# A change to a kernel

A Trainium2 kernel in raw Bass. Each change is traced through the code before it is run; then its result is given, and at the end why.

## The inputs

From the reference program:

~~~python
D_MODEL = 1024
BATCH = 1
SEQ = 256
DEPTH = 2
HG_HEADS = 4
HG_DK = 128
HG_DV = 128
HG_F = HG_HEADS * HG_DK
HG_V = HG_HEADS * HG_DV
HG_CHUNK = 64
SB_HEADS = 8
SB_DH = 64
SB_W = SB_HEADS * SB_DH
SB_BLOCK = 128
PEER_HEADS = 8
PEER_NKEYS = 128
PEER_N = PEER_NKEYS * PEER_NKEYS
PEER_DKEY = 128
PEER_TOPK = 16
PEER_TOK_BLOCK = 16
DN_ALPHA = (2.0 * DEPTH) ** 0.25
DN_BETA = (8.0 * DEPTH) ** -0.25
LN_EPS = 1e-5
RMS_EPS = 1e-6
IN_SIZES = (HG_F, HG_F, HG_V, HG_V, SB_W, SB_W, SB_W, D_MODEL, D_MODEL)
IN_WIDTH = sum(IN_SIZES)
IN_SPLITS = tuple(int(s) for s in np.cumsum(IN_SIZES)[:-1])
GRID_W = 64
CTX_LEN = 256
N_MIXERS = 2
N_HEADS = 16
N_KV_HEADS = 4
HEAD_DIM = D_MODEL // N_HEADS
GROUP = N_HEADS // N_KV_HEADS
Q_DIM = N_HEADS * HEAD_DIM
KV_DIM = N_KV_HEADS * HEAD_DIM
WINDOW = 128
BLOCK = 128
ROPE_THETA = 10000.0
ROPE_QUARTER = HEAD_DIM // 4
CONV_WIDTH = 3
D_FF = 2816
N_MOD = 9
NEG_INF = -1e30
HALF_STEP = 0.5
_drawn_inputs = setup_inputs
def setup_inputs(seed=0):
    out = dict(first_inputs(seed))
    for name, value in second_inputs(seed + 1).items():
        if name != "x":
            out[name + "_2"] = value
    return out
def setup_inputs(seed=0):
    import zlib
    import numpy as np
    out = dict(_drawn_inputs(seed))
    spreads = {}
    factors = {'b_ada': 4.563, 'lb_logits': 8.0, 'hg_norm_g': 32.316, 'attn_sink_2': 8.0}
    for name, (base, spread) in spreads.items():
        noise = np.random.default_rng([zlib.crc32(name.encode()), seed]).standard_normal(out[name].shape)
        drawn = base * np.exp(spread * noise) if base else spread * noise
        out[name] = jnp.asarray(drawn.astype(out[name].dtype))
    for name, factor in factors.items():
        out[name] = (out[name] * factor).astype(out[name].dtype)
    return out
~~~

## The kernel

This version passes the check below. Parts that the changes do not touch are left out, as marked.

~~~python
import math
from contextlib import ExitStack
import numpy as np
import concourse.bass as bass
from concourse import mybir
F32 = mybir.dt.float32
U32 = mybir.dt.uint32
F32R = mybir.dt.float32r
ALU = mybir.AluOpType
ACT = mybir.ActivationFunctionType
AX_X = mybir.AxisListType.X
P = 128
D = 1024
KC = D // P
SEQ = 256
TT = SEQ // P
# ... lines 17 to 20 left out
HG_HEADS = 4
SB_HEADS = 8
SB_DH = 64
PEER_HEADS = 8
TOPK = 16
# ... lines 26 to 35 left out
QUARTER = 1024
# ... lines 37 to 43 stand in the diff
V_C, V_C2, V_CCTX, V_BADA = 0, 8, 16, 24
V_BMOD = 0
# ... lines 46 to 49 left out
class Signal:
    def __init__(self, sem):
        self.sem = sem
        self.base = 0
    def at(self, k):
        return self.base + k
class Steps:
    def __init__(self, eng, count):
        self.eng, self.count, self.n = eng, count, count.base
    def tick(self, ins):
        ins.then_inc(self.count.sem, 1)
        self.n += 1
        self.count.base = self.n
    def wait(self):
        self.eng.wait_ge(self.count.sem, self.n)
    def link(self, ins):
        self.tick(ins)
        self.wait()
    def loop(self, turns, per_turn, body):
        start = self.n
        with self.eng.Fori(0, turns) as i:
            self.n = start + i * per_turn
            body(i)
        self.n = self.count.base = start + turns * per_turn
# ... lines 74 to 96 left out
    def __init__(self, name, n, chunks, cols, source, split, first, index, last, run, off):
        self.name, self.n, self.each, self.cols, self.last = name, n, chunks, cols, last
        self.source, self.split, self.first, self.index = source, split, first, index
        self.run, self.off = run, off
# ... lines 101 to 111 left out
    def __init__(self, order, landed_before):
        self.order, self.landed_before, self.tiles = order, landed_before, 0
class WeightStream:
    SLOTS = 4
    def __init__(self, raw, hi, lo, whole, landed, hi_made, lo_made, used, whole_used):
        self.raw, self.hi, self.lo, self.whole = raw, hi, lo, whole
        self.landed, self.hi_made, self.lo_made = landed, hi_made, lo_made
        self.used, self.whole_used = used, whole_used
        self.groups = []
        self.now = 0
        self.order = []
        self.held_by = []
        self.latest = [None] * self.SLOTS
        self.issued = 0
    def add(self, name, n, chunks, cols, source, split=True, last=None, deep=False):
        first = len(self.order)
# ... lines 128 to 152 left out
    def group(self, after=0):
        at = self.now + after
# ... lines 155 to 171 left out
        at = g.starts(t, 2 * half)
        cols = slice((c0 - at) * g.cols, (c1 - at) * g.cols)
# ... lines 174 to 178 left out
        slot, _ = g.place(t, j, turn)
# ... lines 180 to 228 left out
        before = self.groups[self.groups.index(g) - 1]
# ... lines 230 to 241 left out
        g, t, slot, _ = tile
# ... lines 243 to 268 left out
        first, step = cols.start // 512, cols.step // 512
# ... lines 270 to 280 left out
        unit, at = 2 * t + c0 // 4, c0 % 4
# ... lines 282 to 287 left out
def _build(nc, ctx, a, out):
    def sb(name, shape, dt=F32):
        return ctx.enter_context(nc.sbuf_tensor(name, shape, dt))
    def signal(name):
        return Signal(ctx.enter_context(nc.semaphore(name)))
# ... lines 293 to 299 left out
    y_tok = sb("y_tok", [P, TT, D])
# ... lines 301 to 303 left out
    columns_in = sb("columns", [P, COLUMNS])
    vcol = columns_in[:, 0:4 * P].rearrange("p (g n) -> p g n", g=4)
# ... lines 306 to 315 stand in the diff
    scol = sb("scol", [P, KC])
    bcol = sb("bcol", [P, KC])
# ... lines 318 to 321 left out
    rows = sb("rows", [P, 3, D])
    context_kT = sb("context_kT", [P, 4, SEQ])
    context_v = sb("context_v", [P, TT, NKV * HD])
    ps = ctx.enter_context(nc.psum_tensor("ps", [P, 4, 1024], F32))
    arena, parts, side, first_home = None, None, None, None
# ... lines 327 to 329 left out
    def begin_parts(name, size, dt=F32R, side_size=0):
        nonlocal parts, side, first_home
        inner.close()
        side, first_home = None, None
        if side_size:
            side = inner.enter_context(nc.sbuf_tensor(f"side_{name}", [P, side_size], F32))
# ... lines 336 to 338 left out
        if size:
            parts = inner.enter_context(nc.sbuf_tensor(f"parts_{name}", [P, size], dt))
    def begin_stretch(name, arena_size, parts_size, side_size=0):
        nonlocal arena
        inner.close()
        outer.close()
        arena = outer.enter_context(nc.sbuf_tensor(f"arena_{name}", [P, arena_size], F32))
        begin_parts(name, parts_size, F32R, side_size)
    def carve(*shapes, of=None):
        whole = arena if of is None else of
        at, out_ = 0, []
# ... lines 350 to 364 left out
    unit_free = [signal(f"unit_free_{u}") for u in range(2)]
    vec_step = signal("vec_step")
# ... lines 367 to 370 left out
    late_loaded = signal("late_loaded")
    stored = signal("stored")
    pe_done = signal("pe_done")
    vec_ready = signal("vec_ready")
    act_ready = signal("act_ready")
# ... lines 376 to 380 left out
    cols_ready = signal("cols_ready")
# ... lines 382 to 388 left out
    sb_scored = signal("stick_scores_made")
# ... lines 390 to 396 stand in the diff
    keys_copied = signal("keys_copied")
# ... lines 398 to 451 left out
    weights = WeightStream(raw, w_hi, w_lo, w_whole, halves_landed, hi_made, lo_made, used, whole_used)
# ... lines 453 to 489 left out
        at = MOD_BESIDE * l
# ... lines 491 to 509 left out
    with nc.Block(no_gpsimd_drain=True) as block:
# ... lines 511 to 517 left out
        def _(act):
            act.wait_ge(columns_loaded.sem, 16)
            act.wait_ge(vec_ready.sem, vec_ready.at(1))
# ... lines 521 to 523 left out
        @block.vector
# ... lines 525 to 530 stand in the diff
            v.link(dve.tensor_tensor(lbcol[:, 1, 0, :], vcol[:, 3, V_LB:V_LB + 4],
                                     vcol[:, 3, V_LB + 4:V_LB + 8], ALU.subtract))
            for u in range(2):
                dve.memset(stat[:, u:u + 1], 0.0).then_inc(unit_free[u].sem, 1)
# ... lines 535 to 583 left out
    def project_features(pe, t, bank, x_parts, j=None, turn=None, arrive=None, chunk_arrives=None):
# ... lines 585 to 637 left out
    def project_tokens(pe, t, place, x_parts, arrive=None, chunk_arrives=None):
# ... lines 639 to 679 left out
    def strip_products(pe, unit, start, part, chunks, columns=cond, opens=True):
        for c in range(chunks):
            k = start + c
            at = STRIP * (k % STRIPS)
            mm = pe.matmul(ps[at:at + STRIP, unit, 0:512], columns[:, k, :], part[:, c, :],
                           start=opens and k < STRIPS, stop=k >= KC - STRIPS,
                           skip_group_check=True)
        return mm
    def ada_modulation(l):
        n = ADA_FIRST
        dst, bias = adacol[:, l, :], vcol[:, 0, V_BADA + 48 * l:V_BADA + 48 * (l + 1)]
# ... lines 691 to 693 left out
        with nc.Block(no_gpsimd_drain=True) as block:
# ... lines 695 to 701 stand in the diff
            @block.tensor
# ... lines 703 to 751 left out
    def first_features(scale, shift, full):
        def register(block):
# ... lines 754 to 767 left out
            def _(dve):
# ... lines 769 to 771 left out
                for pair in range(KC // 2):
# ... lines 773 to 775 left out
                    dve.tensor_tensor(hT_lo[:, at, :], full[:, at, :], hT_hi[:, at, :].bitcast(F32),
                                      ALU.subtract).then_inc(pair_split.sem, 1)
# ... lines 778 to 789 left out
    def piece_of(chunk):
        return next(n for n, at in enumerate(PIECES) if chunk < at.stop)
# ... lines 792 to 798 stand in the diff
        with nc.Block(no_gpsimd_drain=True) as block:
            fetching(block, experts, heads)
            @block.tensor
            def _(pe):
                for t in range(TT):
# ... lines 804 to 807 left out
                    mm.then_inc(pe_done.sem, 1)
            @block.scalar
            def _(act):
                s_ = Steps(act, act_step)
# ... lines 812 to 827 left out
            def _(dve):
                dve.scalar_tensor_tensor(out=scol[:], in0=scale, scalar=1.0, in1=gain,
                                         op0=ALU.add, op1=ALU.mult).then_inc(cols_ready.sem, 1)
# ... lines 831 to 833 left out
                dve.reciprocal(stat[:, 4:6], stat[:, 2:4]).then_inc(vec_ready.sem, 1)
# ... lines 835 to 841 left out
    def broadcast_row(pe, column, unit):
        for c in range(KC):
# ... lines 844 to 854 stand in the diff
                sp.wait_ge(pair_split.sem, pair_split.base)
            beside.load_first(sp, w("w_ada", l))
# ... lines 857 to 870 left out
        def _(act):
            for t in range(n):
                split_ahead(act=act, tile=(t, t % 2, t // 2))
                if t == 1:
                    product_wait(act, t)
                    act.activation(sg.rearrange("p h t -> p (h t)"), ps[:, t % 2, :], ACT.Sigmoid)
                    act.activation(km.rearrange("p h t -> p (h t)"), ps[:, t % 2, :],
                                   ACT.Sigmoid, scale=-1.0).then_inc(unit_free[t % 2].sem, 1)
# ... lines 879 to 883 left out
                elif t == 5:
# ... lines 885 to 890 stand in the diff
                unit_wait(dve, 1, 1)
# ... lines 892 to 894 left out
                for h in range(HG_HEADS):
# ... lines 896 to 909 stand in the diff
                    scale_gates()
                if t == 4:
                    dve.wait_ge(forget_logged.sem, forget_logged.at(1))
# ... lines 913 to 926 stand in the diff
                    dve.tensor_copy(dst, ps[:, t % 2, :]).then_inc(unit_free[t % 2].sem, 1)
# ... lines 928 to 932 left out
# ... lines 933 to 947 stand in the diff
                    at = slice(64 * n, 64 * n + 64)
# ... lines 949 to 965 stand in the diff
            if g:
                pe.wait_ge(sb_kept.sem, sb_kept.at(g))
            for n in range(2):
                h = 2 * g + n
                dst = self.summed[64 * n:64 * n + 64, :]
                pe.matmul(dst, self.vb[:, 0, h * 64:(h + 1) * 64], self.S[:, n, 0:SEQ],
                          start=True, stop=False, skip_group_check=True)
# ... lines 973 to 998 stand in the diff
            v.link(dve.tensor_copy(hi, self.summed))
# ... lines 1000 to 1012 stand in the diff
            act.activation(g, ps[:, (t + 1) % 2, :], ACT.Sigmoid).then_inc(unit_free[(t + 1) % 2].sem, 1)
# ... lines 1014 to 1019 stand in the diff
                beside.feed(sp)
            @block.tensor
            def _(pe):
                issued = [0]
# ... lines 1024 to 1060 stand in the diff
                        b = h * TT + t
                        dst = ps[:, 1, t * 512 + h * P:t * 512 + (h + 1) * P]
                        mm = pe.matmul(dst, scores[:, b * P:(b + 1) * P], ia[:, t, h * P:(h + 1) * P],
                                       start=True, stop=(t == 0))
                        if t == 1:
# ... lines 1066 to 1072 stand in the diff
                    for h in range(HG_HEADS):
# ... lines 1074 to 1076 left out
                    mm.then_inc(pe_done.sem, 1)
                if pair == 3:
                    pe.wait_ge(sb_kept.sem, sb_kept.at(stick.GROUPS))
                    beside.turn_rows(pe)
# ... lines 1081 to 1097 stand in the diff
            @block.vector
            def _(dve):
# ... lines 1100 to 1153 stand in the diff
                dve.wait_ge(outputs_kept.sem, outputs_kept.at(1))
# ... lines 1155 to 1157 left out
                dve.tensor_scalar(stat[:, 0:8], stat[:, 0:8], 1.0 / P, RMS_EPS, ALU.mult, ALU.add) \
                   .then_inc(vec_ready.sem, 1)
                v.link(dve.tensor_tensor(o_flat, o_flat, ga.rearrange("p t n -> p (t n)"), ALU.mult))
                dve.wait_ge(act_ready.sem, act_ready.at(2 + NL))
                v.link(dve.reciprocal(stat[:, 16:24], stat[:, 8:16]))
                o_heads = o_flat.rearrange("p (b e) -> p b e", e=P)
# ... lines 1164 to 1170 stand in the diff
                        gain = vcol[:, 3, V_HGG + 4 * l + h:V_HGG + 4 * l + h + 1]
                        src = ps[:, 0, h * SEQ:(h + 1) * SEQ]
# ... lines 1173 to 1179 left out
                    if part == 0:
                        v.wait()
# ... lines 1182 to 1306 left out
        for signal_ in (merged, merged_rounded, merged_split):
# ... lines 1308 to 1423 left out
        for signal_ in (pair_turned, pair_modulated, pair_split):
# ... lines 1425 to 1430 left out
        first = at + (2 * l + k) * KC
# ... lines 1432 to 1502 left out
        def __init__(self, conditions, targets):
            self.conditions, self.targets = conditions, targets
            self.tiles = sum(n for n, _, _, _ in targets)
            self.wide = side[:, 0:2 * STRIP * KC].rearrange("p (c n) -> p c n", c=KC)
            self.row = side[:, 2 * STRIP * KC:2 * STRIP * KC + 512]
            self.turned = ps[:, 3, 512 + SEQ:512 + SEQ + 4 * STRIP].rearrange("p (b n) -> p b n", n=STRIP)
            assert self.tiles * conditions <= STRIP
        def spread(self, dve, v):
            v.link(dve.memset(self.wide, 0.0))
            v.tick(dve.tensor_copy(self.wide[:, :, self.HOME:self.HOME + self.conditions],
                                   cond[:, :, 0:self.conditions]))
# ... lines 1514 to 1516 left out
        def halves(self, pe, first, last):
            for n in range(first, min(last, 2 * self.tiles)):
                tile, half = n // 2, n % 2
                at = self.HOME - self.conditions * tile
                columns = self.wide[:, :, at:at + STRIP]
                if tile == 0:
                    if half == 0:
                        pe.wait_ge(first_beside.sem, first_beside.at(16))
                    start = half * KC // 2
                    strip_products(pe, 3, start, self.first_tile[:, start:start + KC // 2, :], KC // 2,
                                   columns, True)
                    continue
                t = tile - 1
                if half == 0:
                    self.sections = weights.sections(pe, t, t % 2, t // 2)
                start, chunks, (part,) = next(self.sections)
                mm = strip_products(pe, 3, start, part, chunks, columns, False)
                weights.section_done(mm)
# ... lines 1535 to 1616 left out
        tiles, mod_tensor, mod_scalar = modulation_programs(
            l, rows[:, 0, :].rearrange("k (u n) -> k u n", u=2))
# ... lines 1619 to 1737 left out
        def __init__(self, l, hf_tok, index, gate, grow, acts, small):
            self.hf_tok, self.index, self.gate, self.grow, self.acts = hf_tok, index, gate, grow, acts
            self.y = hf_tok
            self.tile = ps[:, EXPERT_UNIT, :]
            self.own_last = l > 0
            self.last_tile = ps[:, EXPERT_UNIT + 1, :] if self.own_last else self.tile
            self.tables = [a[name].rearrange("l n d -> (l n) d") for name in ("peer_u", "peer_v")]
            self.cell = small[:, 32:48]
            self.done, self.fetched = 0, 0
            self.helped = HEADS // 2 if l else HEADS - 6
            self.cells = small[:, 48:80].rearrange("p (s k) -> p s k", s=2)
            self.diagonals = parts[:, 0:2 * SHARED * P].rearrange("p (s r n) -> p s r n", s=2, r=SHARED)
# ... lines 1750 to 1796 left out
        def use(self, dve, head, first, last, turn=0):
# ... lines 1798 to 1889 left out
    def fetching(block, experts, heads, rows_ahead=0):
# ... lines 1891 to 1894 left out
    def renew(dve, v, t):
        v.link(dve.tensor_tensor(x_tok[:, t, :], y_tok[:, t, :], rows[:, 1, :], ALU.mult))
        v.link(dve.tensor_tensor(x_tok[:, t, :], x_tok[:, t, :], rows[:, 2, :], ALU.add))
    def close_layer(block, l, experts):
        last = l == DEPTH - 1
        first, heads = experts.done, HEADS - experts.done
# ... lines 1901 to 2401 left out
        sums = stat[:, 32:40].rearrange("p (t g) -> p t g", g=4)[:, :, 0:parts_y]
# ... lines 2403 to 2412 left out
        cols = slice(g * width, (g + 1) * width)
# ... lines 2414 to 2548 left out
    def token_out(block, name, h, ready=None):
# ... lines 2550 to 2627 left out
        at = V_NG + (l * 6 + k) * KC
# ... lines 2629 to 2637 left out
    def ffn(block, name, parts_y, l, k, gain, closing=None):
# ... lines 2639 to 2659 left out
        at = V_CW + k * KC + c
# ... lines 2661 to 2743 left out
        arrive, row_kept = entry(block)
# ... lines 2745 to 2833 left out
        for signal_ in (conv_tapped, conv_mixed, conv_rounded):
# ... lines 2835 to 2855 left out
    def rotate(dve, v, t, heads, out_, src, cos, sin, tmp, halves=(0, 1)):
# ... lines 2857 to 2942 left out
        arrive, row_kept = entry(block)
# ... lines 2944 to 2997 left out
        for signal_ in (heads_rotated, heads_turned, heads_copied):
# ... lines 2999 to 3002 left out
    def window_attention(block, qkT, rot, rotate_late, kzT, vx, vz, s, pT, band, sink, less_sink):
# ... lines 3004 to 3039 left out
            def values(k):
                i, t = divmod(k, 2)
                pe.wait_ge(copied.sem, copied.at(2 * k + 2))
                if k in (8, 12):
                    pe.wait_ge(cols_ready.sem, cols_ready.at(k // 4 - 1))
                if k == 4:
                    pe.wait_ge(heads_copied.sem, heads_copied.at(TT))
                kv = i // 2
                at = i % 4 * SEQ + t * P
                for c in range(4):
                    v = (vx if c < 2 else vz)[:, c % 2, kv * HD:(kv + 1) * HD]
                    for e in range(2):
                        mm = pe.matmul(ps[64 * e:64 * e + 64, 3, at:at + P], v, pT[:, k % 2, e, c, :],
                                       start=(c == 0), stop=(c == 3), skip_group_check=True)
                mm.then_inc(summed.sem, 1)
# ... lines 3055 to 3153 left out
        for signal_ in (scored, peaked, expd, sink_expd, summed):
            signal_.base += STAGES
        queries_scaled.base += 1
        for signal_ in (heads_rotated, heads_turned, heads_copied):
            signal_.base += TT
        cols_ready.base += KC // 2
        def ready(pe, pair):
            pe.wait_ge(cols_ready.sem, features + pair + 1)
        return ready
    ada_modulation(0)
    for l in range(DEPTH):
# ... lines 3165 to 3171 stand in the diff
            oa_hi, oa_lo, ob_hi, ob_lo = carve((4, SEQ), (4, SEQ), (4, SEQ), (4, SEQ), of=parts)
# ... lines 3173 to 3179 stand in the diff
            if l == 0:
                beside = SideModulation(1, [own, (ADA_FIRST, 0, adacol[:, 1, 0:at].unsqueeze(2),
                                                  vcol[:, 0, V_BADA + 48:V_BADA + 48 + at])])
            else:
# ... lines 3184 to 3200 stand in the diff
        pqT = rest[:, 0:2048].rearrange("p (h t) -> p h t", h=PEER_HEADS)
        keys = rest[:, 2048:3072].rearrange("p (h t) -> p h t", h=PEER_HEADS)
# ... lines 3203 to 3239 left out
    scores, qk, rot, vx, qkT, cos, sin, tmp, band, sink, less_sink, pT = carve(
# ... lines 3241 to 3248 left out
        finish(block, left)
# ... lines 3250 to 3257 stand in the diff
    ang = np.stack([(tok // grid_w).astype(np.float32)[:, None] * freq,
# ... lines 3259 to 3262 left out
    keys = tok.reshape(TT, P)[::-1]
# ... lines 3264 to 3272 stand in the diff
    }
# ... lines 3274 to 3292 left out
    rows = np.zeros((4, P, P), np.float32)
    def put(g, at, name, part=slice(None)):
# ... lines 3295 to 3313 left out
        np.tile(np.arange(TOPK, dtype=np.float32), (P, 1)),
# ... lines 3315 to 3333 left out
~~~

## The check

Each version is built for the chip and then run in the instruction-level simulator with its race detector on. The run must end, and the outputs must be finite and agree with the reference within bounds. A version can fail by a data race, a semaphore race, a deadlock, NaN or inf, wrong values, a read of memory that it has not written, or a refusal by the build. The simulator fills memory that was never written with NaN and refuses most reads of bytes that still belong to an earlier tile. The race detector takes semaphore waits and drains, with what follows from them, as order. Queue order serves between TensorE's matmuls and transposes, except in the row-tile case below; on another engine it does not order a compute instruction's write after an earlier compute instruction's read, whatever the distance. It also counts as data races, when nothing orders them, two engines on one PSUM bank and 32-partition quadrant, reads included; two matmuls from different row tiles of one tiling mode into one bank and quadrant; and two Pool instructions in which different Q7 cores both read or both write the same 16 partitions, the cores being counted from each operand's start partition. A wait on an engine's compute instruction covers its earlier compute instructions. Most reads of SBUF or PSUM bytes last written under another tensor's name are refused, padding included.

## Change 1, to the kernel above

~~~diff
--- before.py
+++ after.py
@@ -37,7 +37,8 @@
 ADA_FIRST = 4
 BESIDE_MIXERS = (12, 10)
 MOD_BESIDE = 2
-LEVELS = (64, 32, 16, 8, 4, 2, 1)
+LEVELS = (16, 8, 4, 2, 1, 64, 32)
+FINE = 5
 STRIP = 32
 CANDS = TOPK + (TOPK - 1) * 8
 STRIPS = P // STRIP
@@ -306,10 +307,14 @@
     ident = columns_in[:, 4 * P:5 * P]
     iota16 = columns_in[:, 5 * P:5 * P + TOPK]
     strip_sum = columns_in[:, 5 * P + TOPK:COLUMNS]
-    tri = sb("tri", [P, P])
+    less_tri = sb("less_tri", [P, P])
     before_neg = sb("before_neg", [P, P])
+    less_ones = sb("less_ones", [P, P])
+    mask_parts = sb("mask_parts", [P, 2, P], F32R)
     ones = sb("ones", [P, P])
-    level_mask = sb("level_mask", [P, len(LEVELS) + 1, P], U32)
+    level_mask = sb("level_mask", [P, P + (FINE + 1) * STRIP], U32)
+    coarse_mask = level_mask[:, 0:P]
+    fine_mask = level_mask[:, P:].rearrange("p (n q) -> p n q", q=STRIP)
     cond = sb("cond", [P, KC, STRIP])
     adacol = sb("adacol", [P, DEPTH, 48])
     modcol = sb("modcol", [P, DEPTH, 72, 2])
@@ -390,7 +395,6 @@
     sb_logged = signal("stick_logs_made")
     sb_lost = signal("stick_losses_made")
     sb_summed = signal("stick_losses_summed")
-    sb_left = signal("stick_rest_made")
     sb_weighed = signal("stick_weights_made")
     sb_valued = signal("stick_values_summed")
     sb_kept = signal("stick_values_kept")
@@ -525,6 +529,7 @@
         def _(dve):
             v = Steps(dve, vec_step)
             v.tick(dve.memset(ones[:], 1.0))
+            v.tick(dve.memset(less_ones[:], -1.0))
             dve.memset(cond[:], 0.0).then_inc(vec_ready.sem, 1)
             dve.wait_ge(columns_loaded.sem, 16)
             v.tick(dve.memset(lbcol[:, 0, 0, :], 0.0))
@@ -695,7 +700,8 @@
             @block.sync
             def _(sp):
                 weights.feed(sp)
-                for dst, src in ((tri, "k_tri"), (before_neg, "k_before_neg"), (level_mask, "k_levels")):
+                for dst, src in ((less_tri, "k_less_tri"), (before_neg, "k_before_neg"),
+                                 (level_mask, "k_levels")):
                     sp.dma_start(dst[:], a[src]).then_inc(late_loaded.sem, 16)
                 sp.dma_start(z_tok[:], a["ctx_2"][0].rearrange("(t p) d -> p t d", p=P)) \
                   .then_inc(late_loaded.sem, 16)
@@ -792,7 +798,7 @@
     def keep_busy(pe, n, to=None):
         to = ps[:, 0, 0:256] if to is None else to
         for _ in range(n):
-            pe.matmul(to, ident[:], level_mask[:, 0:2, :].rearrange("p g n -> p (g n)").bitcast(F32),
+            pe.matmul(to, ident[:], level_mask[:, 0:2 * P].bitcast(F32),
                       start=True, stop=True)
     def context_norm(scale, shift, gain, full, experts, heads):
         normed = y_tok
@@ -844,11 +850,12 @@
             mm = pe.matmul(ps[:, unit, c * P:(c + 1) * P], column(c).to_broadcast([P, P]), ident[:],
                            start=True, stop=True)
         return mm
-    def input_projection(block, l, qa, sg, km, ia, ga, qb, kb, vb, B, cleared, beside, arrive):
+    def input_projection(block, l, qa, sg, km, ia, ga, qb, kb, vb, B, E, cleared, beside, arrive):
         weights.begin(f"in{l}")
-        flat = {4: qa, 2: qb, 3: kb}
+        flat = {4: qa, 3: kb}
         tokens = {0: ia, 6: vb}
         n = 7
+        assert math.frexp(SB_DH)[0] == 0.5 and math.frexp(SB_DH)[1] % 2
         @block.sync
         def _(sp):
             if l:
@@ -885,6 +892,8 @@
                     product_wait(act, t)
                     act.activation(ga.rearrange("p t n -> p (t n)"), ps[:, t % 2, :],
                                    ACT.Sigmoid).then_inc(act_ready.sem, 1)
+            act.wait_ge(cols_ready.sem, cols_ready.at(1))
+            act.activation(E, E, ACT.Exp).then_inc(act_ready.sem, 1)
         @block.vector
         def _(dve):
             def scale_gates():
@@ -896,14 +905,16 @@
                     ins = dve.tensor_scalar(sg[:, h, :], sg[:, h, :], lbcol[:, l, 1, h:h + 1],
                                             lbcol[:, l, 0, h:h + 1], ALU.mult, ALU.add)
                 ins.then_inc(forget_scaled.sem, 1)
+            v = Steps(dve, vec_step)
             if l:
-                renew(dve, Steps(dve, vec_step), 1)
+                renew(dve, v, 1)
             for t in range(n):
                 split_ahead(dve=dve, tile=(t, t % 2, t // 2))
+                if t < 2:
+                    for ap in cleared[3 * t:3 * t + 3]:
+                        dve.memset(ap, 0.0)
                 if t == 0:
-                    for ap in cleared:
-                        dve.memset(ap, 0.0)
-                    beside.spread(dve, Steps(dve, vec_step))
+                    beside.spread(dve, v)
                 if t == 1:
                     continue
                 if t == 2:
@@ -913,14 +924,24 @@
                     for h in range(HG_HEADS):
                         for m in range(TT):
                             b = h * TT + m
-                            dve.tensor_tensor_scan(
+                            v.tick(dve.tensor_tensor_scan(
                                 B[:, b * P:(b + 1) * P], ones[:], sg[:, h, m * P:(m + 1) * P], 0.0,
-                                ALU.mult, ALU.add)
+                                ALU.mult, ALU.add))
+                if t == 5 and l == 0:
+                    dve.wait_ge(late_loaded.sem, 16 * 4)
+                    dve.tensor_copy(mask_parts[:, 0, :], ident)
+                    dve.tensor_copy(mask_parts[:, 1, :], before_neg[:])
+                if t == 5:
+                    level_gaps(dve, v, B, E, 0)
                 product_wait(dve, t)
                 if t == 5:
                     dve.wait_ge(act_ready.sem, act_ready.at(1))
                     g = ga.rearrange("p t n -> p (t n)")
                     dve.tensor_tensor(g, ps[:, t % 2, :], g, ALU.mult) \
+                       .then_inc(unit_free[t % 2].sem, 1)
+                elif t == 2:
+                    dve.tensor_scalar(qb.rearrange("p h t -> p (h t)"), ps[:, t % 2, :],
+                                      1.0 / math.sqrt(SB_DH), None, ALU.mult) \
                        .then_inc(unit_free[t % 2].sem, 1)
                 else:
                     dst = flat.get(t, tokens.get(t)).rearrange("p h t -> p (h t)")
@@ -933,15 +954,15 @@
     class StickBreaking:
         GROUPS = SB_HEADS // 2
         WIDTH = SEQ + P
-        def __init__(self, qb, kb, vb, obT, Y, L, S):
+        def __init__(self, qb, kb, vb, obT, L, S):
             self.qb, self.kb, self.vb, self.obT = qb, kb, vb, obT
-            self.Y, self.L, self.S = Y, L, S
+            self.L, self.S = L, S
             self.bank = [ps[:, 2, n * 512:n * 512 + self.WIDTH] for n in range(2)]
             self.banks = ps[:, 2, :].rearrange("p (h n) -> p h n", h=2)[:, :, 0:self.WIDTH]
             self.summed = ps[:, 3, 512:512 + SEQ]
         def scores(self, pe, g):
             if g:
-                pe.wait_ge(sb_left.sem, sb_left.at(g))
+                pe.wait_ge(sb_weighed.sem, sb_weighed.at(g))
             for keys, queries, cols in ((slice(0, P), slice(0, SEQ), slice(0, SEQ)),
                                         (slice(P, SEQ), slice(P, SEQ), slice(SEQ, self.WIDTH))):
                 for n in range(2):
@@ -949,17 +970,19 @@
                     pe.matmul(self.bank[n][:, cols], self.kb[at, g, keys], self.qb[at, g, queries],
                               start=cols.start == 0, stop=False, skip_group_check=True)
             for n in range(2):
-                for cols in (slice(0, P), slice(SEQ, self.WIDTH)):
-                    mm = pe.matmul(self.bank[n][:, cols], ident[:], before_neg[:],
-                                   start=False, stop=True, skip_group_check=True)
+                edges = self.bank[n].rearrange("p (k s) -> p k s", s=P)[:, 0:3:2, :]
+                mm = pe.matmul(edges, mask_parts[:, 0, :], mask_parts[:, 1, :].unsqueeze(1).to_broadcast([P, 2, P]), start=False, stop=False, skip_group_check=True)
             mm.then_inc(sb_scored.sem, 1)
         def sums(self, pe, g):
             pe.wait_ge(sb_lost.sem, sb_lost.at(g + 1))
             for n in range(2):
                 u, L = self.bank[n], self.L
-                pe.matmul(u[:, 0:SEQ], tri[:], L[:, n, 0:SEQ], start=True, stop=False)
-                pe.matmul(u[:, P:SEQ], ones[:], L[:, n, SEQ:], start=False, stop=True)
-                mm = pe.matmul(u[:, SEQ:], tri[:], L[:, n, SEQ:], start=True, stop=True)
+                pe.matmul(u[:, 0:SEQ], less_tri[:], L[:, n, 0:SEQ],
+                          start=False, stop=False, skip_group_check=True)
+                pe.matmul(u[:, P:SEQ], less_ones[:], L[:, n, SEQ:],
+                          start=False, stop=True, skip_group_check=True)
+                mm = pe.matmul(u[:, SEQ:], less_tri[:], L[:, n, SEQ:],
+                               start=False, stop=True, skip_group_check=True)
             mm.then_inc(sb_summed.sem, 1)
         def values(self, pe, g):
             pe.wait_ge(sb_weighed.sem, sb_weighed.at(g + 1))
@@ -973,26 +996,19 @@
                 mm = pe.matmul(dst[:, P:SEQ], self.vb[:, 1, h * 64:(h + 1) * 64], self.S[:, n, SEQ:],
                                start=False, stop=True, skip_group_check=True)
             mm.then_inc(sb_valued.sem, 1)
-        def sizes(self, act, s_, g):
-            scale = 1.0 / math.sqrt(SB_DH)
+        def logs(self, act, s_, g):
             act.wait_ge(sb_scored.sem, sb_scored.at(g + 1))
-            act.activation(self.Y, self.banks, ACT.Copy, scale=scale)
-            s_.tick(act.activation(self.L, self.banks, ACT.Abs, scale=scale))
-        def logs(self, act, s_):
-            s_.wait()
+            s_.link(act.activation(self.L, self.banks, ACT.Abs))
             s_.link(act.activation(self.L, self.L, ACT.Exp, scale=-1.0))
             act.activation(self.L, self.L, ACT.Ln, bias=1.0).then_inc(sb_logged.sem, 1)
         def weights(self, act, g):
-            act.wait_ge(sb_left.sem, sb_left.at(g + 1))
-            act.activation(self.S, self.S, ACT.Exp).then_inc(sb_weighed.sem, 1)
-        def losses(self, dve, v, g):
+            act.wait_ge(sb_summed.sem, sb_summed.at(g + 1))
+            act.activation(self.S, self.banks, ACT.Exp).then_inc(sb_weighed.sem, 1)
+        def losses(self, dve, g):
             L = self.L
             dve.wait_ge(sb_logged.sem, sb_logged.at(g + 1))
-            dve.scalar_tensor_tensor(out=L, in0=self.Y, scalar=0.0, in1=L,
+            dve.scalar_tensor_tensor(out=L, in0=self.banks, scalar=0.0, in1=L,
                                      op0=ALU.max, op1=ALU.add).then_inc(sb_lost.sem, 1)
-        def rest(self, dve, v, g):
-            dve.wait_ge(sb_summed.sem, sb_summed.at(g + 1))
-            dve.tensor_tensor(self.S, self.Y, self.banks, ALU.subtract).then_inc(sb_left.sem, 1)
         def keep(self, dve, v, g):
             dve.wait_ge(sb_valued.sem, sb_valued.at(g + 1))
             hi, lo = [o[:, g, :] for o in self.obT]
@@ -1000,13 +1016,22 @@
             dve.tensor_tensor(lo, self.summed, hi.bitcast(F32), ALU.subtract) \
                .then_inc(sb_kept.sem, 1)
         def end(self):
-            for signal_ in (sb_scored, sb_logged, sb_lost, sb_summed, sb_left, sb_weighed, sb_valued,
-                            sb_kept):
+            for signal_ in (sb_scored, sb_logged, sb_lost, sb_summed, sb_weighed, sb_valued, sb_kept):
                 signal_.base += self.GROUPS
-    BESIDE_VALUES = ((2, 3, 3, 3), (2, 3, 3, 3))
-    BESIDE_LEVELS = ((2, 1, 2, 1, 2, 1, 2, 2), (2, 1, 1, 1, 1, 0, 1, 2))
+    BESIDE_VALUES = ((2, 3, 3, 3), (2, 2, 3, 3))
+    BESIDE_LEVELS = ((2, 1, 2, 1, 2, 1, 2, 2), (2, 1, 1, 1, 1, 1, 1, 2))
+    def halves(ap, m):
+        r = ap.rearrange("p (b two m) -> p b two m", two=2, m=m)
+        return r[:, :, 0, :], r[:, :, 1, :]
+    def level_gaps(dve, v, B, E, n):
+        m = LEVELS[n]
+        b_lo, b_hi = halves(B, m)
+        e_lo, e_hi = halves(E, m)
+        mid = b_lo[:, :, m - 1:m].to_broadcast([P, 1024 // (2 * m), m])
+        v.link(dve.tensor_tensor(e_hi, b_hi, mid, ALU.subtract))
+        dve.tensor_tensor(e_lo, mid, b_lo, ALU.subtract).then_inc(cols_ready.sem, 1)
     def mixers(l, qa, sg, km, ia, ga, oaT, tmp, beside, stick, gates):
-        B, E, qe, ke, scores, cross, o, sq = tmp
+        B, E, qe, ke, scores, fine, cross, o, sq = tmp
         blocks = HG_HEADS * TT
         def keep_gate(act, t):
             g = gates[:, t * 4:(t + 1) * 4, :].rearrange("p b t -> p (b t)")
@@ -1014,6 +1039,8 @@
         NL = len(LEVELS)
         assert sum(BESIDE_VALUES[l]) + sum(BESIDE_LEVELS[l]) == 2 * beside.tiles
         ahead = weights.first_tile(weights.named(f"gates{l}"))
+        def fine_place(n):
+            return ps[:, 1, n % 4 * SEQ:(n % 4 + 1) * SEQ]
         with nc.Block(no_gpsimd_drain=True) as block:
             @block.sync
             def _(sp):
@@ -1024,37 +1051,47 @@
                 def fill(n):
                     beside.halves(pe, issued[0], issued[0] + n)
                     issued[0] += n
-                def stick_step(n):
-                    g = n // 2
-                    if n % 2:
-                        stick.sums(pe, g)
-                        return
+                def fine_blocks(place, keys, queries):
+                    for b in range(blocks):
+                        for first in range(0, P, STRIP):
+                            cols = slice(b * P + first, b * P + first + STRIP)
+                            mm = pe.matmul(place[first:first + STRIP, b * STRIP:(b + 1) * STRIP],
+                                           keys[:, cols], queries[:, cols],
+                                           start=True, stop=True, skip_group_check=True)
+                    mm.then_inc(pe_done.sem, 1)
+                def coarse_blocks(m, keys, queries):
+                    for b in range(blocks):
+                        for first in range(0, P, 2 * m):
+                            lower = slice(b * P + first, b * P + first + m)
+                            upper = slice(b * P + first + m, b * P + first + 2 * m)
+                            mm = pe.matmul(ps[first:first + m, 0, upper], keys[:, lower],
+                                           queries[:, upper], start=True, stop=True,
+                                           skip_group_check=True)
+                    mm.then_inc(pe_done.sem, 1)
+                def level(n):
+                    pe.wait_ge(vec_ready.sem, vec_ready.at(1 + n))
+                    if n < FINE:
+                        fine_blocks(fine_place(n + 1), ke[n % 2], qe[n % 2])
+                    elif n < NL:
+                        coarse_blocks(LEVELS[n], ke[n % 2], qe[n % 2])
+                    else:
+                        for h in range(HG_HEADS):
+                            mm = pe.matmul(ps[:, 1, 512 + h * P:512 + (h + 1) * P],
+                                           ke[n % 2][:, 2 * h * P:(2 * h + 1) * P],
+                                           qe[n % 2][:, (2 * h + 1) * P:(2 * h + 2) * P],
+                                           start=True, stop=True)
+                        mm.then_inc(pe_done.sem, 1)
+                fine_blocks(fine_place(0), km.rearrange("p h t -> p (h t)"), qa.rearrange("p h t -> p (h t)"))
+                for g in range(stick.GROUPS):
                     stick.scores(pe, g)
                     if g:
                         stick.values(pe, g - 1)
                     fill(BESIDE_VALUES[l][g])
-                for h in range(HG_HEADS):
-                    for t in range(TT):
-                        b = h * TT + t
-                        mm = pe.matmul(ps[:, 0, b * P:(b + 1) * P], km[:, h, t * P:(t + 1) * P],
-                                       qa[:, h, t * P:(t + 1) * P], start=True, stop=True)
-                mm.then_inc(pe_done.sem, 1)
-                for n in range(NL):
-                    stick_step(n)
-                    pe.wait_ge(vec_ready.sem, vec_ready.at(1 + n))
-                    for b in range(blocks):
-                        mm = pe.matmul(ps[:, (n + 1) % 2, b * P:(b + 1) * P],
-                                       ke[:, b * P:(b + 1) * P], qe[:, b * P:(b + 1) * P],
-                                       start=True, stop=True)
-                    mm.then_inc(pe_done.sem, 1)
-                    fill(BESIDE_LEVELS[l][n])
-                stick_step(NL)
-                pe.wait_ge(vec_ready.sem, vec_ready.at(1 + NL))
-                for h in range(HG_HEADS):
-                    mm = pe.matmul(ps[:, 0, h * P:(h + 1) * P], ke[:, 2 * h * P:(2 * h + 1) * P],
-                                   qe[:, (2 * h + 1) * P:(2 * h + 2) * P], start=True, stop=True)
-                mm.then_inc(pe_done.sem, 1)
-                fill(BESIDE_LEVELS[l][NL])
+                    level(2 * g)
+                    fill(BESIDE_LEVELS[l][2 * g])
+                    level(2 * g + 1)
+                    stick.sums(pe, g)
+                    fill(BESIDE_LEVELS[l][2 * g + 1])
                 pe.wait_ge(vec_ready.sem, vec_ready.at(2 + NL))
                 for t in range(TT):
                     for h in range(HG_HEADS):
@@ -1066,7 +1103,7 @@
                             mm = pe.matmul(dst, cross[:, h * P:(h + 1) * P],
                                            ia[:, 0, h * P:(h + 1) * P], start=False, stop=True)
                 mm.then_inc(pe_done.sem, 1)
-                stick.values(pe, NL // 2)
+                stick.values(pe, stick.GROUPS - 1)
             def between(pe, pair):
                 if pair == 2:
                     pe.wait_ge(vec_ready.sem, vec_ready.at(4 + NL))
@@ -1081,17 +1118,22 @@
             @block.scalar
             def _(act):
                 s_ = Steps(act, act_step)
-                for n in range(NL + 1):
-                    if n and n % 2 == 0:
-                        stick.sizes(act, s_, n // 2)
+                def exponentials(n):
                     act.wait_ge(cols_ready.sem, cols_ready.at(1 + n))
-                    act.activation(E[:], E[:], ACT.Exp).then_inc(act_ready.sem, 1)
-                    if n == 0:
-                        stick.sizes(act, s_, 0)
-                    if n % 2 == 0:
-                        stick.logs(act, s_)
-                    else:
-                        stick.weights(act, n // 2)
+                    if n < NL:
+                        act.activation(E[n % 2], E[n % 2], ACT.Exp).then_inc(act_ready.sem, 1)
+                        return
+                    tb, te = [ap.rearrange("p (h t m) -> p h t m", t=TT, m=P) for ap in (B, E[n % 2])]
+                    act.activation(te[:, :, 1, :], tb[:, :, 1, :], ACT.Exp)
+                    act.activation(te[:, :, 0, :], te[:, :, 0, :], ACT.Exp).then_inc(act_ready.sem, 1)
+                exponentials(1)
+                for g in range(stick.GROUPS):
+                    stick.logs(act, s_, g)
+                    if 2 * g + 2 <= NL:
+                        exponentials(2 * g + 2)
+                    stick.weights(act, g)
+                    if 2 * g + 3 <= NL:
+                        exponentials(2 * g + 3)
                 act.wait_ge(vec_ready.sem, vec_ready.at(3 + NL))
                 act.activation(stat[:, 8:16], stat[:, 0:8], ACT.Sqrt).then_inc(act_ready.sem, 1)
                 beside.keep_rows(act)
@@ -1100,54 +1142,57 @@
                 v = Steps(dve, vec_step)
                 q_all = qa.rearrange("p h t -> p (h t)")
                 k_all = km.rearrange("p h t -> p (h t)")
-                def take(n):
+                scores_b = scores.rearrange("p (b t) -> p b t", t=P)
+                fine_b = fine.rearrange("p (b q) -> p b q", q=STRIP)
+                def take_fine(n):
                     dve.wait_ge(pe_done.sem, pe_done.at(n + 1))
-                    mask = level_mask[:, n, :].unsqueeze(1).to_broadcast([P, blocks, P])
                     v.link(dve.copy_predicated(
-                        scores.rearrange("p (b t) -> p b t", t=P), mask,
-                        ps[:, n % 2, :].rearrange("p (b t) -> p b t", t=P)))
-                for n, m in enumerate(LEVELS):
-                    nb = 1024 // (2 * m)
-                    def halves(ap):
-                        r = ap.rearrange("p (b two m) -> p b two m", two=2, m=m)
-                        return r[:, :, 0, :], r[:, :, 1, :]
-                    b_lo, b_hi = halves(B)
-                    e_lo, e_hi = halves(E)
-                    mid = b_lo[:, :, m - 1:m].to_broadcast([P, nb, m])
-                    v.tick(dve.tensor_tensor(e_hi, b_hi, mid, ALU.subtract))
-                    v.wait()
-                    dve.tensor_tensor(e_lo, mid, b_lo, ALU.subtract).then_inc(cols_ready.sem, 1)
+                        fine_b, fine_mask[:, n, :].unsqueeze(1).to_broadcast([P, blocks, STRIP]),
+                        fine_place(n).rearrange("p (b q) -> p b q", q=STRIP)))
+                def gaps(n):
+                    if n < NL:
+                        level_gaps(dve, v, B, E[n % 2], n)
+                    elif n == NL:
+                        tb, te = [ap.rearrange("p (h t m) -> p h t m", t=TT, m=P) for ap in (B, E[n % 2])]
+                        dve.tensor_tensor(te[:, :, 0, :],
+                                          tb[:, :, 0, P - 1:P].to_broadcast([P, HG_HEADS, P]),
+                                          tb[:, :, 0, :], ALU.subtract).then_inc(cols_ready.sem, 1)
+                def scaled(n):
+                    dve.wait_ge(act_ready.sem, act_ready.at(1 + n))
+                    if n >= 2:
+                        dve.wait_ge(pe_done.sem, pe_done.at(n))
+                    if n < NL:
+                        tiles = [halves(ap, LEVELS[n]) for ap in (E[n % 2], qe[n % 2], ke[n % 2], q_all, k_all)]
+                    else:
+                        tiles = [ap.rearrange("p (h t m) -> p h t m", t=TT, m=P)
+                                 for ap in (E[n % 2], qe[n % 2], ke[n % 2], q_all, k_all)]
+                        tiles = [(ap[:, :, 0, :], ap[:, :, 1, :]) for ap in tiles]
+                    (e_lo, e_hi), (_, q_hi), (k_lo, _), (_, qa_hi), (ka_lo, _) = tiles
+                    v.link(dve.tensor_tensor(q_hi, qa_hi, e_hi, ALU.mult))
+                    dve.tensor_tensor(k_lo, ka_lo, e_lo, ALU.mult).then_inc(vec_ready.sem, 1)
+                gaps(1)
+                for n in range(NL + 1):
+                    scaled(n)
                     if n % 2:
-                        stick.losses(dve, v, n // 2)
-                    if n >= 1:
-                        take(n - 1)
+                        stick.losses(dve, n // 2)
+                    if n + 2 <= NL:
+                        dve.wait_ge(vec_ready.sem, vec_ready.at(1 + n))
+                        gaps(n + 2)
+                    if 1 <= n <= FINE + 1:
+                        take_fine(n - 1)
                     if n and n % 2 == 0:
                         stick.keep(dve, v, n // 2 - 1)
-                    dve.wait_ge(act_ready.sem, act_ready.at(1 + n))
-                    if n >= 1:
-                        dve.wait_ge(pe_done.sem, pe_done.at(n + 1))
-                    v.link(dve.tensor_tensor(halves(qe)[1], halves(q_all)[1], e_hi, ALU.mult))
-                    dve.tensor_tensor(halves(ke)[0], halves(k_all)[0], e_lo, ALU.mult) \
-                       .then_inc(vec_ready.sem, 1)
-                    dve.wait_ge(vec_ready.sem, vec_ready.at(1 + n))
-                    if n % 2:
-                        stick.rest(dve, v, n // 2)
-                tiles = [ap.rearrange("p (h t m) -> p h t m", t=TT, m=P) for ap in (B, E, qe, ke, q_all, k_all)]
-                tb, te, tq, tk, tqa, tka = tiles
-                v.link(dve.tensor_copy(te[:, :, 1, :], tb[:, :, 1, :]))
-                dve.tensor_tensor(te[:, :, 0, :], tb[:, :, 0, P - 1:P].to_broadcast([P, HG_HEADS, P]),
-                                  tb[:, :, 0, :], ALU.subtract).then_inc(cols_ready.sem, 1)
-                stick.losses(dve, v, NL // 2)
-                take(NL - 1)
-                dve.wait_ge(act_ready.sem, act_ready.at(1 + NL))
+                    if n == FINE + 1:
+                        for j in range(STRIPS):
+                            strip = slice(j * STRIP, (j + 1) * STRIP)
+                            v.tick(dve.tensor_copy(scores_b[strip, :, strip], fine_b[strip]))
+                        v.wait()
                 dve.wait_ge(pe_done.sem, pe_done.at(NL + 1))
-                v.link(dve.tensor_tensor(tq[:, :, 1, :], tqa[:, :, 1, :], te[:, :, 1, :], ALU.mult))
-                dve.tensor_tensor(tk[:, :, 0, :], tka[:, :, 0, :], te[:, :, 0, :], ALU.mult) \
-                   .then_inc(vec_ready.sem, 1)
-                take(NL)
-                stick.rest(dve, v, NL // 2)
+                v.link(dve.copy_predicated(
+                    scores_b, coarse_mask.unsqueeze(1).to_broadcast([P, blocks, P]),
+                    ps[:, 0, :].rearrange("p (b t) -> p b t", t=P)))
                 dve.wait_ge(pe_done.sem, pe_done.at(NL + 2))
-                dve.tensor_copy(cross[:], ps[:, 0, 0:512]).then_inc(vec_ready.sem, 1)
+                dve.tensor_copy(cross[:], ps[:, 1, 512:1024]).then_inc(vec_ready.sem, 1)
                 dve.wait_ge(pe_done.sem, pe_done.at(NL + 3))
                 o_flat = o.rearrange("p t n -> p (t n)")
                 dve.tensor_copy(o_flat, ps[:, 1, :]).then_inc(outputs_kept.sem, 1)
@@ -1164,7 +1209,7 @@
                 dve.tensor_tensor(o_heads, o_heads,
                                   stat[:, 16:24].unsqueeze(2).to_broadcast([P, 8, P]), ALU.mult) \
                    .then_inc(vec_ready.sem, 1)
-                stick.keep(dve, v, NL // 2)
+                stick.keep(dve, v, stick.GROUPS - 1)
                 dve.wait_ge(pe_done.sem, pe_done.at(4 + NL))
                 for part in range(2):
                     for h in range(HG_HEADS):
@@ -3165,7 +3210,7 @@
         with nc.Block(no_gpsimd_drain=True) as block:
             if l:
                 arrive = close_layer(block, l - 1, experts)
-            begin_stretch(f"layer{l}", 11264, 4096, 1024)
+            begin_stretch(f"layer{l}", 11264, 4096, 1024 + 2 * D)
             (qa, sg, km, ia, ga, qb, kb, vb, work) = carve(
                 (4, SEQ), (4, SEQ), (4, SEQ), (TT, 512), (TT, 512), (4, SEQ), (4, SEQ), (TT, 512),
                 (3072,))
@@ -3173,7 +3218,9 @@
             if not l:
                 arrive = first_features(adacol[:, l, 8:16], lambda c: adacol[:, l, c:c + 1],
                                         arena[:, 0:2048].rearrange("p (c t) -> p c t", t=SEQ))(block)
-            ke, scores, cross = work[:, 0:1024], work[:, 1024:2048], work[:, 2048:2560]
+            scores, cross, fine = work[:, 1024:2048], work[:, 2048:2560], work[:, 2560:2816]
+            E = (rows[:, 1, :], sg.rearrange("p h t -> p (h t)"))
+            qe, ke = (rows[:, 2, :], side[:, 1024:1024 + D]), (work[:, 0:1024], side[:, 1024 + D:1024 + 2 * D])
             at = 4 * ADA_FIRST
             own = (12 - ADA_FIRST, 0, adacol[:, l, at:48].unsqueeze(2),
                    vcol[:, 0, V_BADA + 48 * l + at:V_BADA + 48 * (l + 1)])
@@ -3184,17 +3231,16 @@
                 beside = SideModulation(3, [own, (MOD_BESIDE, 1, modcol[:, 1, 0:4 * MOD_BESIDE],
                                                   vcol[:, 2, V_BMOD:V_BMOD + 4 * MOD_BESIDE])])
             assert beside.tiles == BESIDE_MIXERS[l]
-            input_projection(block, l, qa, sg, km, ia, ga, qb, kb, vb, rows[:, 0, :], (rows[:, 2, :], ke, scores),
-                             beside, arrive)
+            input_projection(block, l, qa, sg, km, ia, ga, qb, kb, vb, rows[:, 0, :], E[0],
+                             (qe[0], ke[0], scores, qe[1], ke[1], fine), beside, arrive)
         oaT, obT = (oa_hi, oa_lo), (ob_hi, ob_lo)
         _, gates = carve((4096,), (2 * KC, SEQ))
         o = y_tok[:, 0, :].rearrange("p (t n) -> p t n", t=TT)
         weights.turn_to(f"beside{l}")
-        Y, L, S = [ap[:, 0:2 * StickBreaking.WIDTH].rearrange("p (n w) -> p n w", n=2)
-                   for ap in (sg.rearrange("p h t -> p (h t)"), y_tok[:, 0, :], y_tok[:, 1, :])]
+        L, S = [y_tok[:, k, 0:2 * StickBreaking.WIDTH].rearrange("p (n w) -> p n w", n=2) for k in range(2)]
         mixers(l, qa, sg, km, ia, ga, oaT,
-               (rows[:, 0, :], rows[:, 1, :], rows[:, 2, :], ke, scores, cross, o, rows[:, 1, :]),
-               beside, StickBreaking(qb, kb, vb, obT, Y, L, S), gates)
+               (rows[:, 0, :], E, qe, ke, scores, fine, cross, o, rows[:, 1, :]),
+               beside, StickBreaking(qb, kb, vb, obT, L, S), gates)
         hf_tok, index, gate, small, rest = carve((TT, D), (TT, PEER_HEADS, TOPK),
                                                  (TT, PEER_HEADS, TOPK), (128,), (8576,))
         index = index.bitcast(U32)
@@ -3250,8 +3296,10 @@
 def constants():
     i = np.arange(P)
     s, t = i[:, None], i[None, :]
-    levels = [s == t] + [(s // (2 * m) == t // (2 * m)) & (s % (2 * m) < m) & (t % (2 * m) >= m)
-                         for m in LEVELS]
+    level = lambda m, t: (s // (2 * m) == t // (2 * m)) & (s % (2 * m) < m) & (t % (2 * m) >= m)
+    q = np.arange(STRIP)[None, :] + s // STRIP * STRIP
+    levels = [np.logical_or.reduce([level(m, t) for m in LEVELS[FINE:]]), s == q] \
+        + [level(m, q) for m in LEVELS[:FINE]]
     tok = np.arange(SEQ)
     grid_w, quarter = 64, HD // 4
     freq = (np.float32(10000.0) ** (-np.arange(quarter, dtype=np.float32) / np.float32(quarter)))
@@ -3264,9 +3312,9 @@
     band = np.where(np.abs(keys[None, :, :] - q[:, :, None]) <= 128, 0.0, NEG).astype(np.float32)
     f = np.float32
     return {
-        "k_tri": (s >= t).astype(f),
+        "k_less_tri": -(s >= t).astype(f),
         "k_before_neg": np.where(s < t, 0.0, NEG).astype(f),
-        "k_levels": np.ascontiguousarray(np.stack(levels, 1).astype(np.uint32)),
+        "k_levels": np.ascontiguousarray(np.concatenate(levels, 1).astype(np.uint32)),
         "k_cos": table(np.cos),
         "k_sin": table(np.sin),
         "k_band": band,
~~~

### Trace

1. The diff, hunk by hunk.
- `LEVELS` becomes (16, 8, 4, 2, 1, 64, 32), with `FINE = 5`.
- Constants: `less_tri`, `less_ones`, `mask_parts` (F32R) and a [P, 320] `level_mask` split into `coarse_mask` and `fine_mask`; `sb_left` goes.
- Setup: a memset of `less_ones`, renamed DMAs on `late_loaded`, a narrower operand for `keep_busy`.
- `input_projection`: `qb` scaled on copy, six clears over t = 0 and 1, ticked scans, `mask_parts` copies, `level_gaps(…, 0)`, one Exp of `E`.
- `StickBreaking`: sums accumulate onto the scores in `ps[:, 2]`; `sizes` and `rest` go, and ACT exponentiates the banks.
- `mixers`: `E`, `qe`, `ke` doubled; fine levels go to quarters of `ps[:, 1]`, coarse levels to `ps[:, 0]`, the cross product to `ps[:, 1, 512:1024]`.
- Allocation: `side` grows by 2048 columns; `fine`, `L` and `S` are rehomed; host constants are reordered.

2. Constants. `level_mask` has 128 + 6·32 = 320 columns. The host concatenates 128 + 32 + 5·32 = 320. `keep_busy` reads columns 0:256, inside that. `fine_mask[:, 0]` is the diagonal, and `fine_mask[:, n]` is level n-1, which matches `fine_place(n)`. These agree.

3. `late_loaded` at 16*4: the loop issues three DMAs and `z_tok` makes four, so 64 is the full count of that block. `mask_parts` is written by DVE at l = 0, t = 5, and PE reads it in the later `mixers` block. The matmul takes F32R for both operands, and `edges` covers columns 0:128 and 256:384 of one bank, N = 256. Closed, as far as the printed lines go.

4. Does the sum add to the score rather than overwrite it? In `scores`, the first matmul of each bank has `start=True`, clearing that bank's bits. The 256:384 matmul finds clear bits and overwrites, and the edges matmul adds. Every column then has its bit set, so the three `start=False` matmuls of `sums` add, as the Trainium skill states for PSUM accumulation. The result is score + mask − tail sum, which the old `Y - banks` gave. The read by `Abs` mid-group is synchronised through `sb_scored`. Closed.

5. Reuse of L, S and bank pair 2. `weights(g)` waits `sb_summed` g+1, behind `values(g-1)` on PE, so S is free. `logs(g)` waits `sb_scored` g+1, behind `sums(g-1)`, so L is free. `scores(g)` waits `sb_weighed.at(g)`, which follows `losses` by way of `sb_lost` and `sb_summed`. Closed without `sb_left`.

6. Counts. `cols_ready` gets 1 in the projection plus `gaps` 1..7, 8 in all. `exponentials` 1..7 plus the projection's Exp also make 8, as the old NL + 1 did. In `mixers`, `pe_done` 1 is the diagonal, and level n gives n + 2, up to 9 at n = 7. `vec_ready.at(1 + n)` is `scaled(n)`. The waits `pe_done.at(NL + 1)` = 8 (level 6) and `at(NL + 2)` = 9 fit.

7. Deadlock? PE at g = 2 runs `values(1)`, needing `keep(0)` at DVE n = 2, which needs `values(0)` from PE at g = 1, issued before level(2). DVE n = 3 needs `losses(1)`, from ACT `logs(1)` after `scores(1)`. ACT runs `exponentials(2)` before `weights(0)`, and `gaps(2)` comes at DVE n = 0. The chain advances; no cycle appears.

8. Scans into the gaps. At t = 4, `v.tick(dve.tensor_tensor_scan(B…))` increments but does not wait. At t = 5 `level_gaps` begins with `v.link(dve.tensor_tensor(e_hi, b_hi, mid, ALU.subtract))`, whose wait follows the read of B. Does a wait stand between? The printed ones are `product_wait(dve, 4)`, on a PE product that has no shown dependence on the scans, and at l = 0 `late_loaded`, a DMA. The body of `split_ahead` is left out. The Trainium skill says that queue order and DRAIN do not make a VectorE read-after-write safe, though it measured one intervening operation as enough to remove stale data. This is a suspected data race, not fully decidable from the printed lines.

9. Banks of the fine levels. `fine_place(n)` is `ps[:, 1, n % 4 * SEQ:(n % 4 + 1) * SEQ]`, with `ps` [P, 4, 1024] in fp32. A bank holds 512 fp32, so places 0 and 1 share the first bank of unit 1, and places 2 and 3 share the second. PE's `fine_blocks` writes all four quadrants through `place[first:first + STRIP, …]`. `take_fine` reads all 128 partitions. Is each take separated from the write of the neighbouring place?

10. First trip. PE `level(0)` waits only `vec_ready.at(1)`, set by `scaled(0)`, and writes `fine_place(1)`, columns 256:512; its end is `pe_done` 2. DVE at n = 0 issues `gaps(2)` and no take. At n = 1 it runs `scaled(1)`: `act_ready.at(2)`, with no `pe_done` wait because of `if n >= 2`. `losses(0)` waits `sb_logged` 1, which follows `scores(0)`, issued before `level(0)`. Next come `vec_ready.at(2)`, `gaps(3)` and `take_fine(0)`.

That take waits `pe_done.at(1)`, the diagonal only, and reads columns 0:256. From `vec_ready` 1 onward, PE can be writing the first bank while DVE reads it. No wait orders `pe_done` 2 before the read, and `level(0)` does not wait for the take.

11. Does a later trip repeat it? At n = 2, `scaled(2)` waits `pe_done.at(2)`; `take_fine(1)` reads place 1 in the first bank, while `level(1)` and `level(2)` write places 2 and 3 in the second. That trip is clean. At n = 3, `scaled(3)` waits `pe_done.at(3)`, so `level(1)` is done. `level(2)`, released by `vec_ready` 3, writes place 3 and ends at `pe_done` 4. `take_fine(2)` waits 3 and reads place 2 in the same bank: the same missing order. At n = 5, `take_fine(4)` waits 5 (`level(3)`), and `level(4)` writes place 5 % 4 = 1 beside place 0: again.

Disjoint columns do not help: the Trainium skill says a TensorE write and a VectorE read in one bank and quadrant collide whatever the addresses.

12. Remaining places. The coarse levels n = 5 and 6 write disjoint blocks of `ps[:, 0]`, and the final `copy_predicated` waits `pe_done.at(8)`, after both. Level 7 writes the second bank of unit 1, whereas `take_fine(5)`, at n = 6, precedes `scaled(7)`, which releases it. The WAR on `E[n % 2]` is covered by the self-wait on `vec_ready.at(1 + n)` before `gaps(n + 2)`. `qe` and `ke` are covered by `pe_done.at(n)`. Space grows by 8 KiB for `side`, less about 1.3 KiB net elsewhere; the total cannot be formed.

13. Weighing. The bank overlap of steps 10 and 11 is left unordered by the printed waits and is met at the first fine level of layer 0. The scan read of step 8 would come earlier and is of the same class. Forecast: a data race, most surely the PSUM bank conflict between `level(0)` and `take_fine(0)`.

Verdict before the run: it fails with a data race (chance of passing: 6 in 100).

### Result

The version failed with a data race.

~~~text
RaceCondition: Single-core race (core 0)
READ(rows) without proper synchronization with prior op WRITE(rows) which is DVE instruction #71, but this READ is only synchronized with DVE instructions through #70.
Prior Instruction I-1070 : DVE TensorScalarPtr wait:S[forget_gates_logged]>=1 out=[dt.float32@rows_set:[[3072, 128], [1, 128]]] in=[dt.float32@ones_set:[[128, 128], [1, 128]], 0, dt.float32@arena_layer0_set+1024:[[11264, 128], [1, 128]]] op0=AluOpType.mult reverse0=False op1=AluOpType.add reverse1=False apply_transpose=False is_tensor_scalar_addr=False is_scalar_tensor_tensor=True is_tensor_tensor_scan=True negate_second_output=False  update:S[vec_step]++1
Current Instruction I-1091 : DVE TensorTensor out=[dt.float32@rows_set+1040:[[3072, 128], [32, 32], [1, 16]]] in=[dt.float32@rows_set+16:[[3072, 128], [32, 32], [1, 16]], dt.float32@rows_set+15:[[3072, 128], [32, 32], [0, 16]]] op=AluOpType.subtract  update:S[vec_step]++1
~~~

## Trying a fix

Step 8: I-1070, a scan into `rows` (DVE #71), precedes I-1091, `level_gaps`' first subtract, synchronised only through #70. A repair supplies `v.wait()` there, covering both layers. Steps 10 and 11's bank overlap needs curing too: every `take_fine` needs a bank apart from both levels possibly running.

~~~diff
--- before.py
+++ after.py
@@ -933,4 +933,5 @@
                     dve.tensor_copy(mask_parts[:, 1, :], before_neg[:])
                 if t == 5:
+                    v.wait()
                     level_gaps(dve, v, B, E, 0)
                 product_wait(dve, t)
@@ -1041,5 +1042,5 @@
         ahead = weights.first_tile(weights.named(f"gates{l}"))
         def fine_place(n):
-            return ps[:, 1, n % 4 * SEQ:(n % 4 + 1) * SEQ]
+            return ps[:, 1 - n // 2 % 2, n % 2 * 512:n % 2 * 512 + SEQ]
         with nc.Block(no_gpsimd_drain=True) as block:
             @block.sync
~~~

The wait counts all eight scan ticks. Fine places rotate over four banks, so `take_fine(k)` never shares one with levels k and k + 1. Places 4 and 5 return to unit 1, clear of the coarse levels; `vec_ready` orders reuse. Counts and space totals are unchanged. The risk is another fault hidden behind the first, in stick breaking or in left-out lines. Chance of passing: 77 in 100.

The patched version passed the check.

The run confirms that nothing else in the patched version fails the check, which is not a run on a chip. The added `v.wait()` cures the reported race and gives up only VectorE's freedom to start the gaps before the scans end; a wait after the scans at t == 4 would serve too. No run tested the `fine_place` hunk alone, so the bank fault it removes rests on the code.

## Why change 1 failed

The rule comes from the check: only waits and drains order VectorE instructions, and `tick` is neither, while the wait in `link` follows its own instruction. In the passing kernel the scans carried no tick and `B` was first read inside `mixers`, in a later `nc.Block`; that boundary likely supplied the order.

On a chip this pair is unsettled. The Trainium skill says DRAIN does not make a VectorE read-after-write safe, but measured one intervening operation as enough. Seven scans and the t == 4 `tensor_copy` stand between, so stale data is unlikely, though that is not a guarantee.

The trace in hindsight. The expected class came about, but step 13 ranked the wrong pair first: "most surely the PSUM bank conflict between `level(0)` and `take_fine(0)`". Step 8 had found the reported pair and left it open because `split_ahead` is left out; the result settles that no order came from there. Two items of step 1 are false, though nothing rests on them: the `keep_busy` operand is 256 columns wide before and after, and `L` and `S` keep their homes in `y_tok[:, 0, :]` and `y_tok[:, 1, :]`, while `Y` goes and `fine` is new. The bank finding of steps 10 and 11 follows from the code, but no run reported it. The patched version lacks it, since any three consecutive places lie in three banks.

When a VectorE read of a buffer that VectorE wrote is moved nearer to its writer, for instance out of a later block, look between the two for a drain or a wait that covers the writer: `tick` alone gives none, and `link` waits only after its own instruction.
